# A change to a kernel

A Trainium2 kernel in raw Bass. Each change is traced through the code before it is run; then its result is given, and at the end why.

## The inputs

From the reference program:

~~~python
D_MODEL = 1024
BATCH = 1
SEQ = 512
DEPTH = 2
DEC_BATCH = 1
DEC_SEQ = 32
PAST_LEN = 256
CHUNK = 64
N_META = 16
A_HEADS = 8
A_NOPE = 64
A_ROPE = 32
A_V = 64
A_LORA = 256
ROPE_THETA = 10000.0
B_QHEADS = 8
B_KVHEADS = 2
B_G = B_QHEADS // B_KVHEADS
B_HD = 64
B_WINDOW = 128
B_WCHUNKS = B_WINDOW // CHUNK
C_HEADS = 4
C_DK = 128
C_DV = 256
C_LOWRANK = 16
C_TAU = 16.0
C_BLOCK = 16
D_FF = 4 * D_MODEL
N_BRANCH = 3
Q_BLOCK = 128
EPS = 1e-6
NEG = -1e30
SPLITS = (A_HEADS * A_NOPE, A_HEADS * A_ROPE, A_LORA, A_ROPE,
          B_QHEADS * B_HD, B_KVHEADS * B_HD, B_KVHEADS * B_HD,
          C_HEADS * C_DK, C_HEADS * C_DK, C_HEADS * C_DV, C_LOWRANK, C_HEADS * C_DV,
          N_BRANCH * D_MODEL)
D_IN = sum(SPLITS)
kernel_name = 'hybrid_mla_swa_gla_stream_step'
_drawn_inputs = setup_inputs
def setup_inputs(seed: int = 0) -> dict:
    key = jax.random.key(seed)
    ks = iter(jax.random.split(key, 32))
    def nrm(shape, scale=1.0):
        return scale * jax.random.normal(next(ks), shape, jnp.float32)
    def gain(shape):
        return 1.0 + 0.05 * jax.random.normal(next(ks), shape, jnp.float32)
    win = min(B_WINDOW, PAST_LEN)
    return {
        'x_prompt': nrm((BATCH, SEQ, D_MODEL)),
        'x_sample': nrm((DEC_BATCH, DEC_SEQ, D_MODEL)),
        'cache_A_ckv': nrm((DEPTH, DEC_BATCH, PAST_LEN, A_LORA)),
        'cache_A_krope': nrm((DEPTH, DEC_BATCH, PAST_LEN, A_ROPE)),
        'cache_A_meta_ckv': nrm((DEPTH, DEC_BATCH, N_META, A_LORA)),
        'cache_A_meta_krope': nrm((DEPTH, DEC_BATCH, N_META, A_ROPE)),
        'cache_B_k': nrm((DEPTH, DEC_BATCH, win, B_KVHEADS, B_HD)),
        'cache_B_v': nrm((DEPTH, DEC_BATCH, win, B_KVHEADS, B_HD)),
        'cache_B_meta_k': nrm((DEPTH, DEC_BATCH, N_META, B_KVHEADS, B_HD)),
        'cache_B_meta_v': nrm((DEPTH, DEC_BATCH, N_META, B_KVHEADS, B_HD)),
        'state_C': nrm((DEPTH, DEC_BATCH, C_HEADS, C_DK, C_DV), 0.5),
        'meta_tokens': nrm((N_META, D_MODEL)),
        'g_pre_mix': gain((DEPTH, D_MODEL)),
        'w_in': nrm((DEPTH, D_MODEL, D_IN), D_MODEL ** -0.5),
        'g_kv': gain((DEPTH, A_LORA)),
        'w_uk': nrm((DEPTH, A_LORA, A_HEADS, A_NOPE), A_LORA ** -0.5),
        'w_uv': nrm((DEPTH, A_LORA, A_HEADS, A_V), A_LORA ** -0.5),
        'b_sinks': nrm((DEPTH, B_QHEADS), 0.5),
        'w_alpha': nrm((DEPTH, C_LOWRANK, C_HEADS * C_DK), C_LOWRANK ** -0.5),
        'b_alpha': nrm((DEPTH, C_HEADS * C_DK), 0.1),
        'g_gla': gain((DEPTH, C_DV)),
        'w_up_a': nrm((DEPTH, A_HEADS * A_V, D_MODEL), (A_HEADS * A_V) ** -0.5),
        'w_up_b': nrm((DEPTH, B_QHEADS * B_HD, D_MODEL), (B_QHEADS * B_HD) ** -0.5),
        'w_up_c': nrm((DEPTH, C_HEADS * C_DV, D_MODEL), (C_HEADS * C_DV) ** -0.5),
        'w_out': nrm((DEPTH, D_MODEL, D_MODEL), D_MODEL ** -0.5),
        'g_post_mix': gain((DEPTH, D_MODEL)),
        'g_pre_mlp': gain((DEPTH, D_MODEL)),
        'w_ff1': nrm((DEPTH, D_MODEL, D_FF), D_MODEL ** -0.5),
        'w_ff2': nrm((DEPTH, D_FF, D_MODEL), D_FF ** -0.5),
        'g_post_mlp': gain((DEPTH, D_MODEL)),
    }
def setup_inputs(seed=0):
    import zlib
    import numpy as np
    out = dict(_drawn_inputs(seed))
    spreads = {}
    factors = {'b_sinks': 8.0}
    for name, (base, spread) in spreads.items():
        noise = np.random.default_rng([zlib.crc32(name.encode()), seed]).standard_normal(out[name].shape)
        drawn = base * np.exp(spread * noise) if base else spread * noise
        out[name] = jnp.asarray(drawn.astype(out[name].dtype))
    for name, factor in factors.items():
        out[name] = (out[name] * factor).astype(out[name].dtype)
    return out
~~~

## The kernel

This version passes the check below. Parts that the changes do not touch are left out, as marked.

~~~python
import concourse.bass as bass
from concourse import mybir
from contextlib import ExitStack
import numpy as np
F32 = mybir.dt.float32
F32R = mybir.dt.float32r
ALU = mybir.AluOpType
ACT = mybir.ActivationFunctionType
AX = mybir.AxisListType
P = 128
D = 1024
KD = D // P
SEQ, META, DEC = 512, 16, 32
T = SEQ + META + DEC
HALF = T // 2
DEPTH = 2
CHUNK = 64
PAST = 256
LORA, KL = 256, 2
A_HEADS, A_NOPE, A_ROPE, A_V = 8, 64, 32, 64
# ... lines 21 to 23 left out
C_HEADS, C_DK, C_DV, C_LR = 4, 128, 256, 16
D_FF = 4 * D
BLK = 16
EPS = 1e-6
A_SCALE = float((A_NOPE + A_ROPE) ** -0.5)
B_SCALE = float(B_HD ** -0.5)
META0, SAMP0 = SEQ, SEQ + META
# ... lines 31 to 36 stand in the diff
def plan_units():
# ... lines 38 to 44 stand in the diff
    units += [("kb", 0), ("vb", 0)] + [("qb", n) for n in range(4)]
    for b in "ab":
# ... lines 47 to 55 left out
UNITS = plan_units()
NU = len(UNITS)
UIDX = {u: n for n, u in enumerate(UNITS)}
def outs_of(kind):
    return (2, 4) if kind in ("up_a", "up_b") else (1, KD)
CONST = {}
# ... lines 62 to 65 left out
    CONST[_name] = (_at, _w)
    _at += _w
NCONST = _at
# ... lines 69 to 78 left out
        self.count = {e: 0 for e in ("pe", "act", "dve", "pool")}
        self.known = known
        self.seen = {}
    def done(self, engine, name=None):
        self.count[engine] += 1
        if name is not None:
            assert (engine, name) not in self.seen, name
            self.seen[engine, name] = self.count[engine]
        return 1
    def at(self, engine, name):
        if self.known is None:
            return 1
        return self.known[engine, name]
def build(nc, io, known):
    st = Steps(known)
    ctx = ExitStack()
    with ctx:
        def sem(name):
            return ctx.enter_context(nc.semaphore(name))
        base = 16512
        place = {"next": base}
        def at(name, shape, dt, offset):
            size = 4 * int(np.prod(shape[1:]))
            assert offset + size <= 229344, (name, offset + size)
            return nc.alloc_sbuf_tensor_at(name, shape, dt, offset=offset)
# ... lines 104 to 107 left out
        row = 4 * T
# ... lines 109 to 112 left out
        r_sig = region(2 * row)
# ... lines 114 to 121 left out
        def split_set(name, n, off):
            return (at(name + "_raw", [P, n, T], F32, off), at(name + "_lo", [P, n, T], F32R, off),
                    at(name + "_hi", [P, n, T], F32R, off + n * row))
# ... lines 125 to 137 left out
        const = at("const", [P, NCONST], F32, r_const)
        par = at("par", [P, NPARAM], F32, r_par)
        g_pre_mix = at("g_pre_mix", [P, KD], F32, r_gpre)
        def c_(name, rows=P):
            a, w = CONST[name]
            return const[0:rows, a:a + w]
# ... lines 144 to 147 left out
        wk = {"next": work}
        def wt(name, shape, dt=F32, off=None):
            size = 4 * int(np.prod(shape[1:]))
            if off is None:
                off = wk["next"]
                wk["next"] += (size + 31) // 32 * 32
            return at(name, shape, dt, off), off
        kra, _ = wt("kra", [P, T])
        keep = wk["next"]
        cproj = [wt(f"cproj{i}", [P, 6, T])[0] for i in range(2)]
        bcum, _ = wt("bcum", [P, T])
        ediag, ediag_off = wt("ediag", [P, NBLK * BLK * (BLK + 1) // 2])
        kfar, _ = wt("kfar", [P, 64 * 28])
# ... lines 161 to 163 left out
        kfar_s, _ = wt("kfar_s", [P, BLK])
        qfar, _ = wt("qfar", [P, 4 * 112])
        qfar_s, _ = wt("qfar_s", [P, BLK])
        kend, _ = wt("kend", [P, T])
        ebl, _ = wt("ebl", [P, T])
        amat, _ = wt("amat", [P, T])
        ktok, _ = wt("ktok", [P, 6, 128])
        state, _ = wt("state", [P, 8, C_DV])
        assert wk["next"] <= 229344, wk["next"]
        gsq = at("gsq", [P, 2, T], F32, r_x)
        oh = at("oh", [P, 2, T], F32, r_x + 2 * row)
        vtok = at("vtok", [P, 6, 256], F32, r_x + 4 * row)
# ... lines 176 to 206 stand in the diff
        ob_raw, ob_lo, ob_hi = split_set("ob", 4, wk["next"])
        wk["next"] += 8 * row
        qb = at("qb", [P, 4, T], F32, wk["next"])
        wk["next"] += 4 * row
        kb, _ = wt("kb", [P, T])
        vb, _ = wt("vb", [P, T])
        v_own, _ = wt("v_own", [P, 4, 128])
        v_prev, _ = wt("v_prev", [80, 3, 128])
        v_mix, _ = wt("v_mix", [MIXED, 128])
        kb_c, _ = wt("kb_c", [P, WIN + META])
        vb_c, _ = wt("vb_c", [P, 128])
        vb_cm, _ = wt("vb_cm", [META, 128])
        assert wk["next"] <= p_off, (wk["next"], p_off)
        dps = [ctx.enter_context(nc.psum_tensor(f"dense{i}", [P, 512], F32)) for i in range(2)]
        ps = ctx.enter_context(nc.psum_tensor("att", [P, 6, 512], F32))
        S0, S1, M_, T0, T1, O_ = range(6)
        PAIRS = [slice(0, 2), slice(3, 5)]
        pe_done, act_done, dve_done, pool_done = (sem(n) for n in ("pe_done", "act_done", "dve_done", "pool_done"))
        w_loaded = [sem(f"w_loaded{s}") for s in range(WSLOTS)]
        w_ahead = [sem(f"w_ahead{s}") for s in range(WSLOTS)]
        par_loaded = sem("par_loaded")
        spilled = sem("x_spilled")
# ... lines 229 to 238 stand in the diff
        w_first, w2_first = sem("first_weights_loaded"), sem("third_weights_loaded")
        x_loaded = [sem(f"x_loaded{i}") for i in range(4)]
        first_sq, first_ms, first_rstd, first_hi, first_lo = (sem("first_" + n) for n in ("sq", "ms", "rstd", "hi", "lo"))
        last_stored = sem("last_stored")
        rtmp = at("rtmp", [P, T], F32, ptf_off)
# ... lines 244 to 249 left out
        VA_TILES = [
            [(ckv, 0, 128, va[:, 0, :]), (ckv, 128, 128, va[:, 1, :])],
            [(ckv, 256, 128, va[:, 2, :]), (ckv, 384, 128, va[:, 3, :])],
# ... lines 253 to 260 stand in the diff
        def kfar_of(i):
            a = 32 * i * (i - 1)
            return kfar[:, a:a + 64 * i]
        def prep_pair(s):
            return PAIRS[PREP_A.index(s) % 2]
# ... lines 266 to 315 left out
        def layer(l, block):
            H = (slice(0, HALF), slice(HALF, T))
            def A(e, n):
                return st.at(e, n)
# ... lines 320 to 444 left out
            def key_count(br, i):
                if br == "a":
                    return 128 * (i + 1) + META if i < 4 else 320
                return (144 if i == 0 else 208) if i < 4 else 192
# ... lines 449 to 476 left out
            def _(pe):
# ... lines 478 to 631 left out
                def prep_a(s):
# ... lines 633 to 660 left out
                                           start=True, stop=True)
                    elif s in (4, 5, 6, 7):
# ... lines 663 to 672 stand in the diff
                            n = 2 * (s - 8) + i
                            for k in range(KL):
# ... lines 675 to 682 left out
                    mm.then_inc(pe_done, st.done("pe", f"prep a {s}"))
                def scores(br, j):
                    _, t, i = JOBS[br][j]
                    if br == "a":
# ... lines 687 to 722 stand in the diff
                        else:
                            pe.wait_ge(act_done, A("act", "b vtok"))
                            pe.wait_ge(dve_done, A("dve", "b vtok"))
                            pe.wait_ge(dve_done, A("dve", f"evac {UIDX['qb', 3]} 0 1"))
# ... lines 727 to 744 left out
                def turn(br, j):
                    _, t, i = JOBS[br][j]
                    pe.wait_ge(pool_done, A("pool", f"{br} prob {j}"))
                    if j >= 1:
# ... lines 749 to 764 stand in the diff
                                    mm = pe.transpose(ps[0:w, T0 + a, 48 * n_:48 * n_ + 48], pb[0:MIXED, a, c0:c0 + w], idn)
# ... lines 766 to 782 left out
                def values(br, j):
# ... lines 784 to 787 left out
                    if br == "a":
                        for a in range(2):
# ... lines 790 to 796 left out
                            else:
                                dst = ps[64 * a:64 * a + 64, O_, 0:MIXED]
# ... lines 799 to 805 stand in the diff
                            dst = ps[64 * t:64 * t + 64, O_, 0:512]
                            pe.matmul(dst, v_own[:, i, hc], ptf[:, 0, :], start=True, stop=False)
# ... lines 808 to 851 left out
            def _(act):
                def store(dst, src, e, name):
                    act.wait_ge({"act": act_done, "dve": dve_done}[e], A(e, name))
                    act.dma_start(dst, src).then_inc(stored, 16)
                    count["stored"] += 16
# ... lines 857 to 867 left out
                def link(ins, name=None):
                    ins.then_inc(act_done, st.done("act", name))
                    act.wait_ge(act_done, st.count["act"])
                def evac(u):
# ... lines 872 to 877 stand in the diff
                            link(act.activation(s, dps[bank_of[u, 0, hf]][:, 0:HALF], ACT.Abs))
                            link(act.activation(s, s, ACT.Exp, scale=-1.0))
                            act.activation(s, s, ACT.Ln, bias=1.0).then_inc(act_done, st.done("act", f"gate ln {u} {hf}"))
                            act.wait_ge(dve_done, A("dve", f"evac {u} 0 {hf}"))
# ... lines 882 to 891 left out
                    for hf in range(2):
# ... lines 893 to 898 left out
                        elif kind == "cg":
# ... lines 900 to 902 left out
                            ins = act.activation(cproj[h % 2][:, 4 + i, H[hf]], src, ACT.Copy)
                        elif kind == "vb":
# ... lines 905 to 910 stand in the diff
                                act.wait_ge(pe_done, A("pe", f"dense {UIDX['up_c', KD - 1]}"))
                            square(u, hf, src)
                            ins = act.activation(mix[:, n, H[hf]], src, ACT.Copy)
# ... lines 914 to 1060 left out
                def prep_a(s):
                    if s == "load":
                        for e, name in (("dve", "gla out 3 1"), ("pe", "gla ms 3"), ("pe", "gla o 3")):
                            act.wait_ge({"dve": dve_done, "pe": pe_done}[e], A(e, name))
                        act.wait_ge(stored, 32 * C_HEADS)
# ... lines 1066 to 1075 stand in the diff
                        act.wait_ge(spilled, 16)
                        act.activation(cksq[:, :, :], ckv[:, :, :], ACT.Square).then_inc(act_done, st.done("act", "ckv sq"))
# ... lines 1078 to 1081 left out
                        act.activation(rstd[:, :], rstd[:, :], ACT.Exp, scale=-0.5).then_inc(act_done, st.done("act", "c rstd"))
                    if s not in ("square", "load", 0) and prep_evac(s) == "act":
# ... lines 1084 to 1094 stand in the diff
                                    act_done, st.done("act", f"prep a {s}" if i == len(VA_TILES[s - 10]) - 1 else None))
                def att(br, j):
                    n = len(JOBS[br])
                    if j < n:
# ... lines 1099 to 1106 left out
                        for a in range(k):
                            act.activation(pb[0:rows, a, 0:w], pb[0:rows, a, 0:w], ACT.Exp, scale=sc,
                                           accum_out=stat[0:rows, j % 2, 8 + a:9 + a]
# ... lines 1110 to 1118 stand in the diff
                        round_tile(ob_hi[:, :, BLOCKS[i]], ob_raw[:, :, BLOCKS[i]], (dve_done, A("dve", f"b o {j - 2}")), f"ob hi {i}")
                for step in order:
# ... lines 1121 to 1165 left out
            def _(dve):
                def link(ins, name=None):
                    ins.then_inc(dve_done, st.done("dve", name))
                    dve.wait_ge(dve_done, st.count["dve"])
# ... lines 1170 to 1177 left out
                def evac(u, outs=None):
# ... lines 1179 to 1188 left out
                    for o in (range(outs_of(kind)[0]) if outs is None else outs):
                        for hf in range(2):
# ... lines 1191 to 1203 left out
                            elif kind == "cv":
# ... lines 1205 to 1207 left out
                                ins = dve.tensor_copy(cproj[h % 2][:, 2 + i, c], src)
# ... lines 1209 to 1216 stand in the diff
                                    dve.wait_ge(stored, 32 * C_HEADS + 32)
                                ins = dve.tensor_copy(kb[:, c], src)
                            elif kind == "qb":
                                ins = dve.tensor_copy(qb[:, n, c], src)
# ... lines 1221 to 1280 left out
                def gla(h, s):
# ... lines 1282 to 1369 left out
                    if s == "v out":
# ... lines 1371 to 1375 left out
                        for k in range(2 * h, 2 * h + 2):
# ... lines 1377 to 1390 stand in the diff
                    if s == 0:
                        dve.wait_ge(act_done, A("act", "c rstd"))
                        for k in range(KL):
                            dve.scalar_tensor_tensor(ckv[:, k, :], ckv[:, k, :], p_("g_kv", k), rstd[:, :], ALU.mult, ALU.mult
                                                     ).then_inc(dve_done, st.done("dve", f"c {k}"))
# ... lines 1396 to 1415 stand in the diff
                def att(br, j, up):
                    n = len(JOBS[br])
                    if j < n:
# ... lines 1419 to 1425 left out
                        if j >= 2:
                            dve.wait_ge(pe_done, A("pe", f"{br} turn {j - 2}"))
                            dve.wait_ge(pool_done, A("pool", f"{br} prob {j - 2}"))
                        elif br == "b":
# ... lines 1430 to 1436 stand in the diff
                            dve.tensor_tensor(pb[:, :, :], ps[:, S0:S1 + 1, 0:nk], mx.to_broadcast([P, 2, nk]), ALU.subtract
                                              ).then_inc(dve_done, st.done("dve", f"a shift {j}"))
                        elif br == "a" and i == 3:
                            nf = nk - META
                            mt = ps[0:rows, M_, 0:32].rearrange("p (a n) -> p a n", a=2)
                            dve.tensor_reduce(sm[:, 0:2], ps[:, S0:S1 + 1, 0:nf], AX.X, ALU.max).then_inc(dve_done, st.done("dve"))
# ... lines 1443 to 1450 stand in the diff
                            link(dve.tensor_tensor(pb[0:rows, :, :], ps[0:rows, S0:S1 + 1, 0:320], ms, ALU.add))
                            link(dve.tensor_reduce(sm[:, 4:6], pb[0:rows, :, :], AX.X, ALU.max))
                            mx = sm[:, 4:6].rearrange("p (a n) -> p a n", n=1)
# ... lines 1454 to 1473 left out
                    if 1 <= j <= n:
# ... lines 1475 to 1479 left out
                        if br == "a":
                            if i < 4:
                                nf = 128 * (i + 1)
                                dve.tensor_copy(ptf[:, :, 0:nf], ps[:, T0:T1 + 1, 0:nf]).then_inc(dve_done, st.done("dve"))
                                dve.tensor_copy(ptm[:, 0:256], ps[0:META, O_, 256:512]).then_inc(dve_done, st.done("dve", f"a turned {jj}"))
# ... lines 1485 to 1491 stand in the diff
                            dve.tensor_copy(ptf[r, 1, :], ps[r, T1, :]).then_inc(dve_done, st.done("dve", f"b turned {jj}"))
                        else:
                            dve.tensor_copy(ptf[:, 0, 0:192], ps[:, T0, 0:192]).then_inc(dve_done, st.done("dve"))
# ... lines 1495 to 1541 left out
            def _(pool):
                def link(ins, name=None):
                    ins.then_inc(pool_done, st.done("pool", name))
                    pool.wait_ge(pool_done, st.count["pool"])
# ... lines 1546 to 1635 left out
                for step in order:
# ... lines 1637 to 1644 left out
                    elif step[0] == "tokens":
                        name = "h" if step[1] == "pre_mix" else "h2"
                        for k in range(KD):
                            if lo_engine(name, k) == "pool":
# ... lines 1649 to 1654 stand in the diff
                        for k in Y_SPLIT[step[1]]:
                            if lo_engine("y", k) == "pool":
# ... lines 1657 to 1671 left out
    def put(name, value, rows=P):
# ... lines 1673 to 1693 left out
    far = 1e34
# ... lines 1695 to 1701 left out
    seen = (k // CHUNK <= q // CHUNK) & (k // CHUNK > q // CHUNK - WIN // CHUNK)
# ... lines 1703 to 1724 left out
    for u, (kind, n) in enumerate(UNITS):
# ... lines 1726 to 1735 left out
        elif kind in ("up_a", "up_b"):
# ... lines 1737 to 1758 left out
OUTPUTS = {"y_out": (D, T), "c_out": (DEPTH, LORA, T), "kr_out": (DEPTH, A_ROPE, T),
# ... lines 1760 to 1762 left out
def kernel(**inputs):
# ... lines 1764 to 1766 left out
    two = range(DEPTH)
    t = lambda a: np.ascontiguousarray(np.swapaxes(a, -1, -2))
    a_ckv = np.concatenate([i["cache_A_ckv"][:, 0], i["cache_A_meta_ckv"][:, 0]], 1)
    a_kr = np.concatenate([i["cache_A_krope"][:, 0], i["cache_A_meta_krope"][:, 0]], 1)
# ... lines 1771 to 1787 left out
    def program(known):
        nc = bacc.Bacc("TRN2", target_bir_lowering=False, num_devices=1)
        io = {k: nc.dram_tensor("in_" + k, v.shape, F32, kind="ExternalInput").ap() for k, v in arrays.items()}
        io.update({k: nc.dram_tensor("out_" + k, v, F32, kind="ExternalOutput").ap() for k, v in OUTPUTS.items()})
        io["x_spill"] = nc.dram_tensor("x_spill", (P, KD, T), F32, kind="Internal").ap()
        return nc, build(nc, io, known)
    _, known = program(None)
    nc, _ = program(known)
# ... lines 1796 to 1806 left out
~~~

## The check

Each version is built for the chip and then run in the instruction-level simulator with its race detector on. The run must end, and the outputs must be finite and agree with the reference within bounds. A version can fail by a data race, a semaphore race, a deadlock, NaN or inf, wrong values, a read of memory that it has not written, or a refusal by the build. The simulator fills memory that was never written with NaN and refuses most reads of bytes that still belong to an earlier tile. The race detector takes semaphore waits and drains, with what follows from them, as order. Queue order serves between TensorE's matmuls and transposes, except in the row-tile case below; on another engine it does not order a compute instruction's write after an earlier compute instruction's read, whatever the distance. It also counts as data races, when nothing orders them, two engines on one PSUM bank and 32-partition quadrant, reads included; two matmuls from different row tiles of one tiling mode into one bank and quadrant; and two Pool instructions in which different Q7 cores both read or both write the same 16 partitions, the cores being counted from each operand's start partition. A wait on an engine's compute instruction covers its earlier compute instructions. Most reads of SBUF or PSUM bytes last written under another tensor's name are refused, padding included.

## Change 1, to the kernel above

~~~diff
--- before.py
+++ after.py
@@ -31,6 +31,8 @@
 MIXED = META + DEC
 CKEYS = PAST + META
 NBLK = T // BLK
+K_META, K_FRAME = CKEYS + META + DEC, CKEYS + 2 * META + DEC
+KCOLS = K_FRAME + SEQ
 NEG = -1e30
 WSLOTS = 3
 SUPER = [(META0, META)] + [(128 * i, 128) for i in range(SEQ // 128)] + [(SAMP0, DEC)]
@@ -38,7 +40,7 @@
     units = [("kralr", 0)]
     for h in range(C_HEADS):
         units += [("cq", h), ("ck", h), ("cv", 2 * h), ("cv", 2 * h + 1), ("cg", 2 * h), ("cg", 2 * h + 1)]
-    units += [("ckv", n) for n in range(2)] + [("qn", n) for n in range(4)] + [("qr", n) for n in range(2)]
+    units += [("qn", 0), ("qn", 1), ("qn", 2), ("ckv", 0), ("ckv", 1), ("qn", 3), ("qr", 0), ("qr", 1)]
     for n in range(KD):
         units += [("gate_c", n), ("up_c", n)]
     units += [("gate_a", 0), ("gate_a", 1)]
@@ -176,31 +178,29 @@
         qe = at("qe", [P, T], F32, r_x + 4 * row + 6144)
         gsig = sig
         cksq = at("cksq", [P, 2, T], F32, r_x)
-        wk["next"] = keep
-        oa_raw, oa_lo, oa_hi = split_set("oa", 4, keep)
-        qn = at("qn", [P, 4, T], F32, keep)
+        q_cat = at("q_cat", [P, A_HEADS, T], F32, keep)
+        oa_raw = at("oa_raw", [P, 4, 2, T], F32, keep)[:, :, 0, :]
+        oa_lo = at("oa_lo", [P, 4, 2, T], F32R, keep)[:, :, 0, :]
+        oa_hi = at("oa_hi", [P, 4, 2, T], F32R, keep)[:, :, 1, :]
         wk["next"] = keep + 8 * row
-        a_tmp = keep + 4 * row
-        ckv = at("ckv", [P, KL, T], F32, a_tmp)
-        cct = at("cct", [P, KL, CKEYS], F32, a_tmp + 2 * row)
-        qr, _ = wt("qr", [P, 2, T])
-        qrot, _ = wt("qrot", [P, 2, T])
-        kn, _ = wt("kn", [P, 4, T])
-        krot, _ = wt("krot", [P, T])
+        k_cat, k_off = wt("k_cat", [P, A_HEADS, KCOLS])
+        qr = at("qr", [P, 2, T], F32, k_off + 6 * 4 * KCOLS)
+        qcos = at("qcos", [P, T], F32, k_off + 4 * 4 * KCOLS)
+        ckv, _ = wt("ckv", [P, KL, T])
+        cct = at("cct", [P, KL, CKEYS], F32, r_sig + row)
         va, _ = wt("va", [P, 4, 512])
-        va_mix, _ = wt("va_mix", [MIXED, 512])
-        kn_c, _ = wt("kn_c", [P, 4, CKEYS])
+        va_48, _ = wt("va_48", [P, 512])
+        va_mix, va_cm = va_48[0:MIXED, :], va_48[64:64 + META, :]
         va_c, _ = wt("va_c", [P, 2, 512])
-        va_cm, _ = wt("va_cm", [META, 512])
-        kr_c, _ = wt("kr_c", [P, CKEYS])
         p_off = wk["next"]
         prob = [wt(f"prob{i}", [P, 1056])[0] for i in range(2)]
         wuk = at("wuk", [P, KL, 512], F32, p_off)
         wuv = at("wuv", [P, KL, 512], F32, p_off + 4096)
         ptf_off = wk["next"]
         ptf, _ = wt("ptf", [P, 2, 512])
-        ptm, _ = wt("ptm", [META, 512])
+        ptm, _ = wt("ptm", [META, 256])
         stat, _ = wt("stat", [P, 2, 24])
+        k_rope = at("k_rope", [P, KCOLS], F32, ptf_off + row)
         a_end = wk["next"]
         assert a_end <= 229344, a_end
         wk["next"] = keep + 8 * row
@@ -229,10 +229,11 @@
         x_back = sem("x_back")
         a_loaded = {n: sem(f"a_{n}_loaded") for n in ("w_uk", "a_ckv", "w_uv", "a_kr")}
         b_loaded = sem("b_cache_loaded")
+        k_spread = sem("rope_keys_spread")
         state_loaded = sem("state_loaded")
         stored = sem("outputs_stored")
         block_sems = [pe_done, act_done, dve_done, pool_done, *w_loaded, *w_ahead, par_loaded, spilled, x_back, *a_loaded.values(),
-                      b_loaded, state_loaded, stored]
+                      b_loaded, k_spread, state_loaded, stored]
         ahead_loaded = sem("ahead_loaded")
         block_sems.append(ahead_loaded)
         ones_loaded, rest_loaded = sem("ones_loaded"), sem("rest_loaded")
@@ -253,8 +254,8 @@
             [(cct, 0, 128, va_c[:, 0, :]), (cct, 128, 128, va_c[:, 1, :])],
             [(cct, PAST, META, va_cm[:, :]), (ckv, META0, MIXED, va_mix[:, :])],
         ]
-        PREP_A = [0, 1, 2, 4, 3] + list(range(5, len(VA_TILES) + 10))
-        PREP_A_OVER = [("act", "prep a 12"), ("dve", "prep a 13"), ("dve", "krot"), ("dve", "qrot 1")]
+        PREP_A = [0, 1, 2, 4, 3, 5, 10, 11, 6, 7, 8, 9, 12, 13]
+        PREP_A_OVER = [("act", "prep a 12"), ("dve", "prep a 13"), ("act", "qraw 1"), ("dve", "qrot 1")]
         def ediag_of(j):
             a = NBLK * (BLK * j - j * (j - 1) // 2)
             return ediag[:, a:a + NBLK * (BLK - j)]
@@ -663,10 +664,10 @@
                         if s == 4:
                             pe.wait_ge(dve_done, A("dve", "c 1"))
                             pe.wait_ge(a_loaded["w_uk"], 16)
-                        for hf in range(2):
+                        for hf, (c0, n) in enumerate(((0, 256), (256, T - 256))):
                             for k in range(KL):
-                                mm = pe.matmul(ps[:, pair + hf, 0:HALF], wuk[:, k, 128 * (s - 4):128 * (s - 4) + 128],
-                                               ckv[:, k, H[hf]], start=(k == 0), stop=(k == KL - 1))
+                                mm = pe.matmul(ps[:, pair + hf, 0:n], wuk[:, k, 128 * (s - 4):128 * (s - 4) + 128],
+                                               ckv[:, k, c0:c0 + n], start=(k == 0), stop=(k == KL - 1))
                     elif s in (8, 9):
                         pe.wait_ge(a_loaded["a_ckv"], 16)
                         for i in range(2):
@@ -687,36 +688,21 @@
                         if j >= 1:
                             pe.wait_ge(dve_done, A("dve", f"a shift {j - 1}"))
                         if j == 0:
-                            pe.wait_ge(a_loaded["a_kr"], 16)
+                            pe.wait_ge(k_spread, 16 * A_HEADS)
                             for e, name in PREP_A_OVER:
                                 pe.wait_ge({"act": act_done, "dve": dve_done, "pool": pool_done}[e], A(e, name))
                         for a in range(2):
                             h = 2 * t + a
-                            r64, r32 = slice(64 * a, 64 * a + 64), slice(32 * (h % 4), 32 * (h % 4) + 32)
-                            if i < 4:
-                                qc, nk = slice(128 * i, 128 * i + 128), 128 * (i + 1)
-                                pe.matmul(ps[:, S0 + a, 0:nk], qn[r64, t, qc], kn[r64, t, 0:nk], start=True, stop=False,
-                                          skip_group_check=True)
-                                pe.matmul(ps[:, S0 + a, 0:nk], qrot[r32, h // 4, qc], krot[r32, 0:nk], start=False, stop=True,
-                                          skip_group_check=True)
-                                mdst = ps[:, S0 + a, nk:nk + META] if i < 3 else ps[:, M_, 16 * a:16 * a + 16]
-                                pe.matmul(mdst, qn[r64, t, qc], kn[r64, t, META0:META0 + META],
-                                          start=(i == 3 and a == 0), stop=False, skip_group_check=True)
-                                mm = pe.matmul(mdst, qr[r32, h // 4, qc],
-                                               krot[r32, META0:META0 + META], start=False, stop=True, skip_group_check=True)
-                                if i == 3 and a == 0:
-                                    mm.then_inc(pe_done, st.done("pe"))
-                                    pe.wait_ge(pe_done, st.count["pe"])
+                            if i < 3:
+                                mm = pe.matmul(ps[:, S0 + a, 0:META + 128 * (i + 1)], q_cat[:, h, 128 * i:128 * i + 128],
+                                               k_cat[:, h, K_META:K_FRAME + 128 * (i + 1)], start=True, stop=True)
+                            elif i == 3:
+                                pe.matmul(ps[:, S0 + a, 0:SEQ], q_cat[:, h, 384:SEQ], k_cat[:, h, K_FRAME:KCOLS], start=True, stop=True)
+                                mm = pe.matmul(ps[:, M_, META * a:META * a + META], q_cat[:, h, 384:SEQ], k_cat[:, h, K_META:K_FRAME],
+                                               start=(a == 0), stop=True, skip_group_check=True)
                             else:
-                                qc = slice(META0, T)
-                                for c0, n, key in ((0, CKEYS, kn_c[r64, t, :]), (CKEYS, MIXED, kn[r64, t, META0:T])):
-                                    pe.matmul(ps[0:MIXED, S0 + a, c0:c0 + n], qn[r64, t, qc], key, start=(c0 == 0), stop=False,
-                                              skip_group_check=True)
-                                for c0, n, key, rope in ((0, PAST, kr_c[r32, 0:PAST], qrot), (288, DEC, krot[r32, SAMP0:T], qrot),
-                                                         (256, META, kr_c[r32, PAST:CKEYS], qr),
-                                                         (272, META, krot[r32, META0:SAMP0], qr)):
-                                    mm = pe.matmul(ps[0:MIXED, S0 + a, c0:c0 + n], rope[r32, h // 4, qc], key, start=False,
-                                                   stop=True, skip_group_check=True)
+                                mm = pe.matmul(ps[0:MIXED, S0 + a, 0:K_META], q_cat[:, h, META0:T], k_cat[:, h, 0:K_META],
+                                               start=True, stop=True)
                     else:
                         if j >= 1:
                             pe.wait_ge(dve_done, A("dve", f"b bias {j - 1}"))
@@ -749,16 +735,15 @@
                         pe.wait_ge(dve_done, A("dve", f"{br} turned {j - 1}"))
                     if j >= 2:
                         pe.wait_ge(dve_done, A("dve", f"{br} o {j - 2}"))
-                    nk = key_count(br, i)
                     pb = prob_view(br, j)
                     if br == "a":
                         for a in range(2):
                             if i < 4:
                                 for kt in range(i + 1):
-                                    pe.transpose(ps[:, T0 + a, 128 * kt:128 * kt + 128], pb[:, a, 128 * kt:128 * kt + 128],
+                                    pe.transpose(ps[:, T0 + a, 128 * kt:128 * kt + 128], pb[:, a, META + 128 * kt:META + 128 * kt + 128],
                                                  c_("ident"))
                                 mm = pe.transpose(ps[0:META, O_, 256 + 128 * a:384 + 128 * a],
-                                                  pb[:, a, nk - META:nk], c_("ident"))
+                                                  pb[:, a, 0:META], c_("ident"))
                             else:
                                 idn = const[0:MIXED, 0:MIXED]
                                 for n_, (c0, w) in enumerate(((0, 128), (128, 128), (CKEYS, MIXED), (PAST, META))):
@@ -799,7 +784,7 @@
                                 pe.matmul(dst, va_c[:, 0, hc], ptf[:, a, 0:48], start=True, stop=False)
                                 pe.matmul(dst, va_c[:, 1, hc], ptf[:, a, 48:96], start=False, stop=False)
                                 pe.matmul(dst, va_mix[:, hc], ptf[0:MIXED, a, 96:144], start=False, stop=False)
-                                mm = pe.matmul(dst, va_cm[:, hc], ptf[0:META, a, 144:192], start=False, stop=True)
+                                mm = pe.matmul(dst, va_cm[:, hc], ptf[64:64 + META, a, 144:192], start=False, stop=True)
                     else:
                         hc = slice(64 * t, 64 * t + 64)
                         if i < 4:
@@ -872,6 +857,8 @@
                     kind, n = UNITS[u]
                     if kind.startswith("gate"):
                         act.wait_ge(*sig_free(kind[-1], n))
+                        if kind == "gate_c" and n == 1:
+                            act.wait_ge(pe_done, A("pe", "prep a 13"))
                         for hf in range(2):
                             s = sig[:, n % 2, H[hf]]
                             act.wait_ge(pe_done, A("pe", f"half {u} 0 {hf}"))
@@ -905,6 +892,7 @@
                             if hf == 0:
                                 act.wait_ge(dve_done, A("dve", f"a o {len(jobs) - 1}"))
                                 act.wait_ge(pe_done, A("pe", f"a values {len(jobs) - 1}"))
+                                act.wait_ge(stored, 32 * C_HEADS + 32)
                             ins = act.activation(vb[:, H[hf]], src, ACT.Copy)
                         elif kind == "out":
                             if hf == 0 and n == 0:
@@ -1066,10 +1054,27 @@
                         for dst, name in ((wuk, "w_uk"), (cct, "a_ckv"), (wuv, "w_uv")):
                             act.dma_start(dst[:, :, :], io[name][bass.ds(l, 1)].rearrange("a (k p) n -> p (a k) n", p=P)
                                           ).then_inc(a_loaded[name], 16)
-                        act.dma_start(kr_c[:, :], io["a_kr"][bass.ds(l, 1)].rearrange("a p n -> (a p) n")).then_inc(a_loaded["a_kr"], 16)
+                        act.wait_ge(pool_done, A("pool", "rope zero"))
+                        a_kr = io["a_kr"][bass.ds(l, 1)].rearrange("a p n -> (a p) n")
+                        act.dma_start(k_rope[64:96, 0:PAST], a_kr[64:96, 0:PAST]).then_inc(a_loaded["a_kr"], 16)
+                        act.dma_start(k_rope[96:128, PAST:CKEYS], a_kr[96:128, PAST:CKEYS]).then_inc(a_loaded["a_kr"], 16)
+                    if s in (2, 3):
+                        act.wait_ge(dve_done, A("dve", f"evac {UIDX['qr', s - 2]} 0 1"))
+                        for j in range(4):
+                            act.activation(q_cat[96:128, 4 * (s - 2) + j, :], qr[32 * j:32 * j + 32, s - 2, :], ACT.Copy
+                                           ).then_inc(act_done, st.done("act", f"qraw {s - 2}" if j == 3 else None))
+                    if s in (2, 5):
+                        if s == 2:
+                            act.wait_ge(dve_done, A("dve", "rope k"))
+                            act.wait_ge(a_loaded["a_kr"], 32)
+                        else:
+                            act.wait_ge(dve_done, A("dve", "qrot 1"))
+                            act.wait_ge(act_done, A("act", "qraw 1"))
+                        for h in range(0, 4) if s == 2 else range(4, A_HEADS):
+                            act.dma_start(k_cat[64:128, h, :], k_rope[64:128, :]).then_inc(k_spread, 16)
                     if s == 2:
                         store(io["c_out"][bass.ds(l, 1)].rearrange("a (k p) n -> p (a k) n", p=P), ckv[:, :, :], "dve", "c 1")
-                        store(io["kr_out"][bass.ds(l, 1)].rearrange("a p n -> (a p) n"), krot[0:32, :], "dve", "krot")
+                        store(io["kr_out"][bass.ds(l, 1)].rearrange("a p n -> (a p) n"), kra[64:96, :], "dve", "krot")
                     if s == "square":
                         act.wait_ge(dve_done, A("dve", f"evac {UIDX['ckv', 1]} 0 1"))
                         act.wait_ge(pe_done, A("pe", f"gla ms {C_HEADS - 2}"))
@@ -1084,11 +1089,21 @@
                         act.wait_ge(pe_done, A("pe", f"prep a {s}"))
                         pair = prep_pair(s)
                         if s < 8:
-                            act.activation(kn[:, s - 4, :].rearrange("p (a n) -> p a n", a=2), ps[:, pair, 0:HALF], ACT.Copy
-                                           ).then_inc(act_done, st.done("act", f"prep a {s}"))
+                            if s == 6:
+                                act.wait_ge(dve_done, A("dve", "qrot 1"))
+                            for a, r in ((0, slice(0, 64)), (1, slice(64, 128))):
+                                h = 2 * (s - 4) + a
+                                act.activation(k_cat[0:64, h, K_FRAME:KCOLS].rearrange("p (a n) -> p a n", a=2), ps[r, pair, 0:256], ACT.Copy
+                                               ).then_inc(act_done, st.done("act"))
+                                act.activation(k_cat[0:64, h, CKEYS:K_META], ps[r, pair.start + 1, 256:256 + MIXED], ACT.Copy
+                                               ).then_inc(act_done, st.done("act"))
+                                act.activation(k_cat[0:64, h, K_META:K_FRAME], ps[r, pair.start + 1, 256:256 + META], ACT.Copy
+                                               ).then_inc(act_done, st.done("act", f"prep a {s}" if a == 1 else None))
                         elif s < 10:
-                            act.activation(kn_c[:, 2 * (s - 8):2 * (s - 8) + 2, :], ps[:, pair, 0:CKEYS], ACT.Copy
-                                           ).then_inc(act_done, st.done("act", f"prep a {s}"))
+                            for a, r in ((0, slice(0, 64)), (1, slice(64, 128))):
+                                h = 4 * (s - 8) + a
+                                act.activation(k_cat[0:64, h:h + 3:2, 0:CKEYS], ps[r, pair, 0:CKEYS], ACT.Copy
+                                               ).then_inc(act_done, st.done("act", f"prep a {s}" if a == 1 else None))
                         else:
                             for i, (_, _, n, dst) in enumerate(VA_TILES[s - 10]):
                                 act.activation(dst, ps[0:n, pair.start + i, :], ACT.Copy).then_inc(
@@ -1110,9 +1125,6 @@
                                            ).then_inc(act_done, st.done("act", f"{br} exp {j}" if a == k - 1 else None))
                     if br == "a" and j >= 6 and (j - 6) % 5 == 0:
                         t = (j - 6) // 5
-                        if t == 0:
-                            act.wait_ge(pe_done, A("pe", "prep a 13"))
-                            act.wait_ge(stored, 32 * C_HEADS + 32)
                         round_tile(oa_hi[:, t, :], oa_raw[:, t, :], (dve_done, A("dve", f"a o {5 * t + 4}")), f"oa hi {t}")
                     if br == "b" and j >= 7:
                         i = j - 7
@@ -1209,8 +1221,13 @@
                             elif kind in ("ckv", "qr", "qn"):
                                 if hf == 0:
                                     dve.wait_ge(pe_done, A("pe", f"gla ms {C_HEADS - 1 if kind == 'qr' else C_HEADS - 2}"))
-                                dst = {"ckv": ckv, "qr": qr, "qn": qn}[kind]
-                                ins = dve.tensor_copy(dst[:, n, c], src)
+                                    if kind == "ckv":
+                                        dve.wait_ge(pe_done, A("pe", f"gla far {C_HEADS - 1} 1"))
+                                if kind == "qn":
+                                    dve.tensor_copy(q_cat[0:64, 2 * n, c], src[0:64, :]).then_inc(dve_done, st.done("dve"))
+                                    ins = dve.tensor_copy(q_cat[0:64, 2 * n + 1, c], src[64:128, :])
+                                else:
+                                    ins = dve.tensor_copy({"ckv": ckv, "qr": qr}[kind][:, n, c], src)
                             elif kind == "kb":
                                 if hf == 0:
                                     dve.wait_ge(pe_done, A("pe", f"a values {len(jobs) - 1}"))
@@ -1377,14 +1394,14 @@
                             dve.wait_ge(act_done, A("act", f"oc hi {k}"))
                             dve.tensor_tensor(oc_lo[:, k, :], oc_raw[:, k, :], oc_hi[:, k, :].bitcast(F32), ALU.subtract
                                               ).then_inc(dve_done, st.done("dve", f"oc lo {k}"))
-                def rotate(dst, raw, pair, rows, name, last):
-                    c2 = c_("cos", rows).rearrange("p (a n) -> p a n", a=2)
-                    s2 = c_("sin", rows).rearrange("p (a n) -> p a n", a=2)
-                    t = rtmp[0:rows, :].rearrange("p (a n) -> p a n", a=2)
-                    dve.tensor_tensor(dst.rearrange("p (a n) -> p a n", a=2), raw.rearrange("p (a n) -> p a n", a=2), c2, ALU.mult).then_inc(dve_done, st.done("dve"))
-                    dve.tensor_tensor(t, ps[0:rows, pair, 0:HALF], s2, ALU.mult).then_inc(dve_done, st.done("dve", name))
+                def rotate(cosx, raw, pair, rows, name):
+                    two = lambda ap: ap.rearrange("p (a n) -> p a n", a=2)
+                    a, w = CONST["cos"]
+                    dve.tensor_tensor(cosx, raw, const[rows, a:a + w], ALU.mult).then_inc(dve_done, st.done("dve"))
+                    a, w = CONST["sin"]
+                    dve.tensor_tensor(two(rtmp[rows, :]), ps[rows, pair, 0:HALF], two(const[rows, a:a + w]), ALU.mult
+                                      ).then_inc(dve_done, st.done("dve", name))
                     dve.wait_ge(dve_done, st.count["dve"])
-                    link(dve.tensor_tensor(dst, dst, rtmp[0:rows, :], ALU.add), last)
                 def prep_a(s):
                     if s in ("square", "load"):
                         return
@@ -1396,20 +1413,40 @@
                     if s == 1:
                         dve.wait_ge(stored, 32 * C_HEADS)
                         dve.wait_ge(pe_done, A("pe", "prep a 1"))
-                        rotate(krot[0:96, :], kra[0:96, :], prep_pair(1), 96, "prep a 1", None)
-                        dve.tensor_copy(krot[96:128, :], krot[0:32, :]).then_inc(dve_done, st.done("dve", "krot"))
+                        rotate(kra[64:96, :], kra[64:96, :], prep_pair(1), slice(64, 96), "prep a 1")
+                        link(dve.tensor_tensor(kra[64:96, :], kra[64:96, :], rtmp[64:96, :], ALU.add), "krot")
+                        dve.wait_ge(pool_done, A("pool", "rope zero"))
+                        dve.tensor_copy(k_rope[64:96, K_FRAME:KCOLS], kra[64:96, 0:SEQ]).then_inc(dve_done, st.done("dve"))
+                        dve.tensor_copy(k_rope[64:96, K_META - DEC:K_META], kra[64:96, SAMP0:T]).then_inc(dve_done, st.done("dve"))
+                        for c0 in (CKEYS, K_META):
+                            dve.tensor_copy(k_rope[96:128, c0:c0 + META], kra[64:96, META0:SAMP0]
+                                            ).then_inc(dve_done, st.done("dve", "rope k" if c0 == K_META else None))
                     if s in (2, 3):
                         dve.wait_ge(pe_done, A("pe", f"prep a {s}"))
-                        rotate(qrot[:, s - 2, :], qr[:, s - 2, :], prep_pair(s), P, f"prep a {s}", f"qrot {s - 2}")
+                        rotate(qcos[:, :], qr[:, s - 2, :], prep_pair(s), slice(0, P), f"prep a {s}")
+                        for j in range(4):
+                            r = slice(32 * j, 32 * j + 32)
+                            dve.tensor_tensor(q_cat[64:96, 4 * (s - 2) + j, :], qcos[r, :], rtmp[r, :], ALU.add
+                                              ).then_inc(dve_done, st.done("dve", f"qrot {s - 2}" if j == 3 else None))
+                        dve.wait_ge(dve_done, st.count["dve"])
                     if s >= 4 and prep_evac(s) == "dve":
                         pair = prep_pair(s)
                         dve.wait_ge(pe_done, A("pe", f"prep a {s}"))
                         if s < 8:
-                            dve.tensor_copy(kn[:, s - 4, :].rearrange("p (a n) -> p a n", a=2), ps[:, pair, 0:HALF]
-                                            ).then_inc(dve_done, st.done("dve", f"prep a {s}"))
+                            if s == 7:
+                                dve.wait_ge(act_done, A("act", "qraw 1"))
+                            for a, r in ((0, slice(0, 64)), (1, slice(64, 128))):
+                                h = 2 * (s - 4) + a
+                                dve.tensor_copy(k_cat[0:64, h, K_FRAME:KCOLS].rearrange("p (a n) -> p a n", a=2), ps[r, pair, 0:256]
+                                                ).then_inc(dve_done, st.done("dve"))
+                                dve.tensor_copy(k_cat[0:64, h, CKEYS:K_META], ps[r, pair.start + 1, 256:256 + MIXED]).then_inc(dve_done, st.done("dve"))
+                                dve.tensor_copy(k_cat[0:64, h, K_META:K_FRAME], ps[r, pair.start + 1, 256:256 + META]
+                                                ).then_inc(dve_done, st.done("dve", f"prep a {s}" if a == 1 else None))
                         elif s < 10:
-                            dve.tensor_copy(kn_c[:, 2 * (s - 8):2 * (s - 8) + 2, :], ps[:, pair, 0:CKEYS]
-                                            ).then_inc(dve_done, st.done("dve", f"prep a {s}"))
+                            for a, r in ((0, slice(0, 64)), (1, slice(64, 128))):
+                                h = 4 * (s - 8) + a
+                                dve.tensor_copy(k_cat[0:64, h:h + 3:2, 0:CKEYS], ps[r, pair, 0:CKEYS]
+                                                ).then_inc(dve_done, st.done("dve", f"prep a {s}" if a == 1 else None))
                         else:
                             for i, (_, _, n, dst) in enumerate(VA_TILES[s - 10]):
                                 dve.tensor_copy(dst, ps[0:n, pair.start + i, :]).then_inc(dve_done, st.done("dve", f"prep a {s}" if i == len(VA_TILES[s - 10]) - 1 else None))
@@ -1430,7 +1467,8 @@
                             dve.wait_ge(pe_done, A("pe", f"a turn {len(jobs) - 1}"))
                         if br == "a" and i < 4:
                             nf = 128 * (i + 1)
-                            link(dve.memset(ps[0:CHUNK, S0:S1 + 1, nf - CHUNK:nf], NEG))
+                            c0 = nf if i == 3 else META + nf
+                            link(dve.memset(ps[0:CHUNK, S0:S1 + 1, c0 - CHUNK:c0], NEG))
                         if br == "a" and i < 3:
                             link(dve.tensor_reduce(sm[:, 4:6], ps[:, S0:S1 + 1, 0:nk], AX.X, ALU.max))
                             mx = sm[:, 4:6].rearrange("p (a n) -> p a n", n=1)
@@ -1443,8 +1481,8 @@
                             link(dve.tensor_reduce(sm[:, 2:4], mt, AX.X, ALU.max))
                             link(dve.tensor_tensor(sm[:, 4:6], sm[:, 0:2], sm[:, 2:4], ALU.max))
                             mx = sm[:, 4:6].rearrange("p (a n) -> p a n", n=1)
-                            dve.tensor_tensor(pb[:, :, 0:nf], ps[:, S0:S1 + 1, 0:nf], mx.to_broadcast([P, 2, nf]), ALU.subtract).then_inc(dve_done, st.done("dve"))
-                            dve.tensor_tensor(pb[:, :, nf:nk], mt, mx.to_broadcast([P, 2, META]), ALU.subtract
+                            dve.tensor_tensor(pb[:, :, META:nk], ps[:, S0:S1 + 1, 0:nf], mx.to_broadcast([P, 2, nf]), ALU.subtract).then_inc(dve_done, st.done("dve"))
+                            dve.tensor_tensor(pb[:, :, 0:META], mt, mx.to_broadcast([P, 2, META]), ALU.subtract
                                               ).then_inc(dve_done, st.done("dve", f"a shift {j}"))
                         elif br == "a":
                             ms = c_("mask_s", MIXED).rearrange("p (a n) -> p a n", a=1).to_broadcast([MIXED, 2, 320])
@@ -1485,7 +1523,7 @@
                             else:
                                 dve.tensor_copy(ptf[:, :, 0:96], ps[:, T0:T1 + 1, 0:96]).then_inc(dve_done, st.done("dve"))
                                 dve.tensor_copy(ptf[0:MIXED, :, 96:144], ps[0:MIXED, T0:T1 + 1, 96:144]).then_inc(dve_done, st.done("dve"))
-                                dve.tensor_copy(ptf[0:META, :, 144:192], ps[0:META, T0:T1 + 1, 144:192]).then_inc(dve_done, st.done("dve", f"a turned {jj}"))
+                                dve.tensor_copy(ptf[64:64 + META, :, 144:192], ps[0:META, T0:T1 + 1, 144:192]).then_inc(dve_done, st.done("dve", f"a turned {jj}"))
                         elif i < 4:
                             dve.tensor_copy(ptf[:, 0, :], ps[:, T0, :]).then_inc(dve_done, st.done("dve"))
                             r = slice(0 if i > 0 else 64, 80)
@@ -1649,6 +1687,10 @@
                                 lo_tile(h_lo[:, k, :], h_raw[:, k, :], h_hi[:, k, :], f"{name} lo {k}", f"{name} hi {k}")
                     elif step[0] == "gla":
                         gla(step[1], step[2])
+                    elif step == ("prep_a", "load"):
+                        pool.wait_ge(pe_done, A("pe", f"gla o {C_HEADS - 1}"))
+                        pool.wait_ge(stored, 32 * C_HEADS)
+                        pool.memset(k_rope[:, :], 0.0).then_inc(pool_done, st.done("pool", "rope zero"))
                     elif step[0] == "att":
                         att(step[1], step[2])
                     elif step[0] == "split_y":
~~~

### Trace

1. The hunks in order.
   - Constants: K_META = 272+16+32 = 320, K_FRAME = 336, KCOLS = 848.
   - `plan_units`: qn 0-2, ckv 0-1, qn 3, qr 0-1.
   - Buffers: q_cat, k_cat, k_rope and qcos are new. qr, ckv and cct move. va_mix and va_cm share va_48, ptm is halved, and oa is interleaved.
   - Semaphore `k_spread` joins `block_sems`.
   - PREP_A and PREP_A_OVER change.
   - PE: projection split 256/304, one matmul per score, shifted transposes, va_cm at partition 64.
   - ACT: waits at gate_c 1 and vb, split rope loads, raw queries, eight spread DMAs, and k_cat evacuation; one wait pair removed.
   - DVE: ckv/qn evacuation, rotation, k_cat evacuation, mask columns, i = 3 prob layout, ptf rows 64:80.
   - Pool: memset of k_rope.

2. Layout, in bytes from `keep`, with row = 2240. q_cat is 0..17920. k_cat has 8 heads of 3392 B, 17920..45056. ckv is 45056..49536, va ..57728, va_48 ..59776, va_c ..63872 (= p_off), prob ..72320 (= ptf_off), ptf ..76416, ptm ..77440, stat ..77632. k_rope is 74560..77952, which runs 320 B past `a_end`; its own `at` assertion covers that. The A layout grows by 2944 B. `work` is left out, so no total can be formed. Branch B ends at 17920+37056 = 54976, below p_off.

3. Are head 3's operands overwritten by the queries? q_cat heads 6 and 7 lie on the first two rows of cproj[1]. qn 3 waits for `gla ms 2` itself, and ckv 0 precedes it on DVE and waits for `gla far 3 1`. ckv also lies over ediag from element 3984 and over the start of kfar. PE reads of kfar are covered by the far wait. Whether the last ediag, q and k readers precede far 1 is in left-out lines, so this stays unproved, with no printed unordered pair.

4. qr occupies 38272..42752, under k_cat heads 6 and 7. qcos occupies 31488..33728, under head 4. Spread DMAs for heads 0..3 end at 31488, exactly where qcos starts. Those for heads 4..7 follow `qrot 1` and `qraw 1`. In step 6 ACT waits for `qrot 1` before heads 4 and 5. In step 7 DVE waits for `qraw 1` before heads 6 and 7. `qrot 1` follows `prep a 3`, so PE's reads of qr are covered.

5. Who writes k_rope before the spread? Pool zeroes all 848 columns after `gla o 3` and stored ≥ 128. The DMAs into [64:96, 0:256] and [96:128, 256:272] wait for `rope zero`, as do the DVE copies. ACT waits for `rope k` and a_kr ≥ 32, the full count of two DMAs. The Trainium skill's DMA page says only the full count means landed, and the wait asks for it. Those bytes become ptf, ptm and stat later, after scores 0, which wait for k_spread ≥ 128 = 8·16.

6. Could the pool wait on `stored` be met by later stores? c_out is issued after ACT itself waited for 128, so all 128 have arrived by then. No other increment can fill the count.

7. Arithmetic of scores. Frame keys hold rope in rows 64:96 and zeros in 96:128. Meta keys are the reverse. q_cat holds rotated values in 64:96 and raw ones in 96:128. Hence q·k uses the rotated query for frames and the raw one for meta keys, as the removed matmuls did. Sample columns are 0:256 cache, 256:272 cached meta, 272:288 meta, 288:320 decode, the old order, so `mask_s` still fits.

8. Projection evacuation: bank 0 columns 0:256 and bank 1 columns 0:256 make tokens 0..511. Bank 1 columns 256:304 are tokens 512..559, going to 272:320, and the first 16 also go to 320:336. Steps 8 and 9 fill 0:272 for heads {0,2},{1,3},{4,6},{5,7}. Every column of rows 0:64 is written; rows 64:128 come from the spread.

9. Masks and prob. i = 0: nk = 144, mask ends at 144. i = 2: nk = 400, mask ends at 400. i = 3: S banks hold 512 frame columns, mask ends at 512, and pb takes meta in 0:16 and frames in 16:528. Transposes read META+128·kt and 0:META, which agrees. In bank M_, a = 0 starts and clears bits, and a = 1 writes columns 16:32 without start, thus overwriting, as the PSUM page of the Trainium skill describes.

10. Row tiles. The scores now contract over all 128 rows, so the removed in-between wait has nothing left to order. va_cm contracts 16 rows from partition 64, and its partner ptf[64:80] starts there too. In the same group va_mix contracts 48 rows from 0, which takes a 64-row tile against a 32-row one, so this is not one tiling mode. The i = 3 meta matmul on rows 0:16 belongs to an earlier job. The wait between jobs on O_ is left out, but its reuse needs the previous `a o`.

11. Rotation in place: kra[64:96] is overwritten after PE's `prep a 1`. The sum is linked before k_rope copies and the kr_out store. Each DVE add takes two inputs with equal start partitions. The wait after the four q_cat adds protects qcos and rtmp against the next pass.

12. oa_raw t lies on q_cat head 2t, oa_hi t on head 2t+1. Block i of oa_raw is written after that job's scores. oa_hi waits for `a o 5t+4`, after all five jobs. Its old waits guarded ckv and cct, which no longer lie there. kb and vb overlap ckv, and both wait for stored ≥ 160.

13. cct lies on sig slot 1, 2176 B in 2240. gate_c 1 waits for PE `prep a 13`, its last reader. A cycle would need gate_c 1 before the late prep evacuations in ACT's order. The `order` list is left out, as is the place of ckv relative to head 3's far step, so no printed cycle follows.

14. The printed hazards close. The riskiest new access is k_cat over qr and qcos, closed by the `qrot 1` and `qraw 1` waits. What remains is the unseen step order: a cycle at gate_c 1 or ckv first, then a race on ediag. The forecast is a pass.

Verdict before the run: it passes the check (chance of passing: 69 in 100).

### Result

The version passed the check. It also gave the right result on a Trainium2 chip.

## Why change 1 passed

A near version failed with a data race:

~~~text
RaceCondition: Serialization hazard (Pool instruction with Q7 core 4 writing SBUF partitions 64-79 then Pool instruction with Q7 core 0 writing SBUF partitions 64-79): the earlier instruction is Pool instruction #184 and engine Pool is only synchronized with Pool instructions through #182 when the current instruction issues; two Q7 cores both reading, or both writing, the same 16 SBUF partitions at the same time can corrupt data and hang the Pool engine (seen on trn2 hardware). Make the Pool engine wait for the earlier instruction's completion before it issues the current one.
Earlier instruction:
[cut]
~~~

From that version to this one:

~~~diff
--- before.py
+++ after.py
@@ -1691,5 +1691,5 @@
                         pool.wait_ge(pe_done, A("pe", f"gla o {C_HEADS - 1}"))
                         pool.wait_ge(stored, 32 * C_HEADS)
-                        pool.memset(k_rope[64:128, :], 0.0).then_inc(pool_done, st.done("pool", "rope zero"))
+                        pool.memset(k_rope[:, :], 0.0).then_inc(pool_done, st.done("pool", "rope zero"))
                     elif step[0] == "att":
                         att(step[1], step[2])
~~~

The easiest place to break is the new Pool `memset`, because it is issued with no wait that covers the Pool instruction before it. The message shows this: when it issues, Pool is synchronized with Pool only through #182, and #184 is still open. Its two printed waits, on `gla o` and `stored`, do not cover #184.

In the near version the operand was `k_rope[64:128, :]`. Q7 cores are counted from the operand's start partition, so core 0 wrote 64-79. Core 4 of #184 wrote the same partitions, which puts that operand's start at 0. Which instruction #184 is stands in left-out lines. Two cores writing one group of 16 partitions with no wait is the fault, and the rule comes from the message.

`pool.memset(k_rope[:, :], 0.0)` starts at 0, so core 4 writes 64-79 in both instructions. The GPSIMD page of the Trainium skill says that a core starts the next instruction once its own share of the last is finished. The missing wait therefore no longer matters. Rows 0:64 are zeroed only to align the cores: the spread copies only `k_rope[64:128, :]`.

The chip gave the right result for this version; no chip run of the near version is shown.

The trace in hindsight. The forecast was right. The pass was carried by steps 5 to 9, which trace the new key buffers, their waits and columns. Step 5 reached the deciding `memset` but checked only who writes `k_rope` and when. It never compared the operand's start partition with the Pool instruction ahead of it, so the risk that broke the near version was left unexamined.

Step 3 rested on left-out readers of `ediag`, step 13 on the left-out `order`, and step 4 on the left-out `prep_evac`, which decides the engine of each evacuation. The result settles those doubts for this build: no cycle at `gate_c` 1 and no race on `ediag` was reported.

To carry over. When a Pool instruction is added with no wait covering the Pool instruction before it, compare the start partitions of both operands and map the Q7 cores from each start. A slice that touches only the needed rows can put a different core on the same 16 partitions.
